# A change to a kernel

A Trainium2 kernel in Tile. Each change is traced through the code before it is run; then its result is given, and at the end why.

## The inputs

From the reference program:

~~~python
D_MODEL = 1024
BATCH = 1
SEQ = 256
DEPTH = 1
MIX_WIDTH = D_MODEL
M_HEADS = 4
M_HEAD_DIM = (MIX_WIDTH // 2) // M_HEADS
M_WIDTH = M_HEADS * M_HEAD_DIM
CONV_WIDTH = 4
CHUNK = 64
D_HEADS = 4
D_HEAD_DIM = (MIX_WIDTH // 2) // (2 * D_HEADS)
D_WIDTH = D_HEADS * 2 * D_HEAD_DIM
Q_BLOCK = 128
P_HEADS = 8
N_KEYS = 128
N_EXPERTS = N_KEYS * N_KEYS
P_TOPK = 16
P_QUERY_DIM = 256
P_HALF = P_QUERY_DIM // 2
TOKEN_BLOCK = 128
EPS = 1e-6
NEG = -1e30
N_HEADS = 8
HEAD_DIM = 64
ATTN_WIDTH = N_HEADS * HEAD_DIM
IDX_HEADS = 8
IDX_DIM = 64
TOPK_MAX = 256
CONV_CH = 512
CONV_WIDTH_2 = 31
D_FF = -(-8 * D_MODEL // (3 * 256)) * 256
N_MOD = 6
_drawn_inputs = setup_inputs
def setup_inputs(seed=0):
    out = dict(first_inputs(seed))
    for name, value in second_inputs(seed + 1).items():
        if name != "x":
            out[name + "_2"] = value
    return out
def setup_inputs(seed=0):
    import zlib
    import numpy as np
    out = dict(_drawn_inputs(seed))
    spreads = {}
    factors = {'norm1_g': 8.0,
     'conv_b': 8.0,
     'mlstm_norm_g': 8.0,
     'lambda_k1': 4.907,
     'lambda_q2': 5.778,
     'lambda_k2': 7.214,
     'diff_norm_g': 8.0,
     'norm2_g': 8.0,
     'peer_sub_keys': 2.794,
     'peer_u': 3.217,
     'peer_v': 2.68,
     'norm_mix_g_2': 4.287,
     'b_dw_2': 8.0,
     'conv_ln_g_2': 24.161,
     'conv_ln_b_2': 25.595,
     'norm_ffn_g_2': 8.0,
     'norm_final_g_2': 7.75}
    for name, (base, spread) in spreads.items():
        noise = np.random.default_rng([zlib.crc32(name.encode()), seed]).standard_normal(out[name].shape)
        drawn = base * np.exp(spread * noise) if base else spread * noise
        out[name] = __import__('jax').numpy.asarray(drawn.astype(out[name].dtype))
    for name, factor in factors.items():
        out[name] = (out[name] * factor).astype(out[name].dtype)
    return out
~~~

## The kernel

This version passes the check below. Parts that the changes do not touch are left out, as marked.

~~~python
import math
from collections import deque
from contextlib import ExitStack
import numpy as np
import concourse.bass as bass
import concourse.bacc as bacc
import concourse.tile as tile
from concourse import mybir
from concourse._compat import with_exitstack
from concourse.bass_utils import run_bass_kernel_spmd as _run
F32 = mybir.dt.float32
F32R = mybir.dt.float32r
BF = mybir.dt.bfloat16
F16 = mybir.dt.float16
U32 = mybir.dt.uint32
I32 = mybir.dt.int32
AF = mybir.ActivationFunctionType
OP = mybir.AluOpType
AX = mybir.AxisListType
PSUM = bass.MemoryType.PSUM
DRAM = bass.MemoryType.DRAM
T = 256
D = 1024
C = D // 128
EPS = 1e-6
LAM_INIT = 0.8 - 0.6 * math.exp(0.0)
MASKED = -1e30
TAKEN = -3e38
NB = 128
NPRE = 68
UTOP = 2
UKEEP = 7
TG = 16
OG = 8
RC = 16
RW = 8
GI = 8
LOADS = 9
SPLITS = 4
GSCALE = 32768.0
FA = 4
CT = "422666666664664654564455666677675764"
DE = (4, 6)
SC = (("s", "s", "a3"), ("s", "s", "a3", "a0", "a1"))
CH = "00001001221103110111101002120011"
FW = 2
PA = 7
HP = "0000001000000000100000000000000001000000"
SMALL = {}
# ... lines 50 to 56 left out
NSMALL = _o
class Kx:
    def __init__(self, ctx, tc, a, order):
        self.tc, self.nc, self.a, self.order = tc, tc.nc, a, order
        p = lambda **kw: ctx.enter_context(tc.tile_pool(**kw))
# ... lines 62 to 73 left out
        self.hi_dve = {k for k, f in zip(order, HP) if f == "1"}
        self.tasks, self.chores = [], deque()
        self.side_cycle, self.side_i = ("s",), 0
    def load(self, n, u):
        if (n, u) in self.seen:
            return
        d = self.a[n]
        u0 = u - u % 2
        k = min(2, d.shape[0] - u0)
        t = self.wraw.tile([128, 2, 1024], F32, name="raw")
        self.nc.sync.dma_start(t[:, :k], d[u0:u0 + k].rearrange("u p f -> p u f"))
        for i in range(k):
            self.raw[n, u0 + i] = t[:, i]
            self.seen.add((n, u0 + i))
    def fill(self, hi=None, lo=None):
        o = self.order
        while self.nload < min(len(o), self.pos + LOADS) and (hi is None or self.pos):
            self.load(*o[self.nload])
            self.nload += 1
        while self.nhi < min(len(o), self.pos + SPLITS + 1 if hi is None else hi):
            k = o[self.nhi]
            t = self.whip.tile([128, 1024], F32R, name="whi")
            if k in self.hi_dve:
                self.nc.vector.tensor_copy(t, self.raw[k])
            else:
                self.nc.scalar.copy(t, self.raw[k])
            self.ready[k] = t
            self.nhi += 1
        while self.nlo < min(len(o), self.pos + SPLITS if lo is None else lo):
            k = o[self.nlo]
            t = self.wlop.tile([128, 1024], F32R, name="wlo")
# ... lines 105 to 109 left out
    def w(self, n, u, fill=True):
        assert self.order[self.pos] == (n, u), (self.order[self.pos], n, u)
        if fill:
            self.fill()
        self.pos += 1
        return self.ready.pop((n, u))
    def tick(self, chores=1):
        for g in list(self.tasks):
            if next(g, self) is self:
                self.tasks.remove(g)
        for _ in range(chores):
            if self.chores:
                self.chores.popleft()()
    def drain(self):
        while self.tasks:
            self.tick(0)
    def main(self):
        return self.mainp.tile([128, 512], F32, name="m")
    def side(self):
        t = self.side_cycle[self.side_i % len(self.side_cycle)]
        self.side_i += 1
        if t == "s":
            return self.sidep.tile([128, 512], F32, name="s")
        return self.accp.tile([128, 512], F32, name=t)
    def bank(self, i):
        return self.accp.tile([128, 512], F32, name=f"a{i}")
    def sm(self, name):
        a, b = SMALL[name]
        return self.small[:, a:b]
    def mm3(self, out, w, x, start, stop):
        mm = self.nc.tensor.matmul
        kw = dict(skip_group_check=True)
        mm(out, w[0], x[0], start=start, stop=False, **kw)
        mm(out, w[0], x[1], start=False, stop=False, **kw)
        mm(out, w[1], x[0], start=False, stop=stop, **kw)
    def chunk(self, w, x, out, nk=8, off=0):
        for k in range(nk):
            s = slice(off + k * 128, off + (k + 1) * 128)
            self.mm3(out, (w[0][:, s], w[1][:, s]), (x[0][:, k], x[1][:, k]), k == 0, k == nk - 1)
    def unit(self, n, u, x):
        w = self.w(n, u)
        p = self.main()[:, :T]
        self.chunk(w, x, p)
        return p
    def units(self, n, u, x, get, fill=True):
        ws = [self.w(n, u, fill), self.w(n, u + 1, False)]
        ps = [get(i)[:, :T] for i in range(2)]
        for k in range(8):
            for w, p in zip(ws, ps):
                s = slice(k * 128, (k + 1) * 128)
                self.mm3(p, (w[0][:, s], w[1][:, s]), (x[0][:, k], x[1][:, k]), k == 0, k == 7)
        return ps
# ... lines 162 to 171 left out
        def step(n):
            if ahead:
                s = slice(n * 128, (n + 1) * 128)
                for w, p in zip(ws, outs):
                    self.mm3(p[:, :T + 2], (w[0][:, s], w[1][:, s]), (hi[:, n], lo[:, n]), n == 0, n == 7)
# ... lines 177 to 206 left out
    def settle_raw(self, i, rstd, t, scale=1.0):
        nc, p = self.nc, self.outs[i]
        b = self.normp.tile([128, 1], F32, name="stb", bufs=6)
        nc.vector.tensor_scalar(b, p[:, T:T + 1], scale, None, op0=OP.mult)
        nc.vector.tensor_tensor(t, p[:, :T], rstd, op=OP.mult)
        return t, b
    def settle(self, i, rstd, out, func=AF.Identity, scale=1.0):
        t, b = self.settle_raw(i, rstd, out, scale)
        self.nc.scalar.activation(t, t, func, bias=b, scale=scale)
    def kunit(self, n, u, x, banks, first, last):
        w = self.w(n, u)
        for i in range(8):
            s = slice(i * 128, (i + 1) * 128)
            self.mm3(banks[i // 2][:, (i % 2) * T:(i % 2 + 1) * T], (w[0][:, s], w[1][:, s]), x,
                     first and i % 2 == 0, last)
    def kpair(self, units, xs, banks, first, last):
        ws = [self.w(n, u, i == 0) for i, (n, u) in enumerate(units)]
        for b in range(4):
            for w, x, f, l in zip(ws, xs, (first, False), (False, last)):
                for i in (2 * b, 2 * b + 1):
                    s = slice(i * 128, (i + 1) * 128)
                    self.mm3(banks[b][:, (i % 2) * T:(i % 2 + 1) * T], (w[0][:, s], w[1][:, s]), x,
                             f and i % 2 == 0, l)
    def split(self, hi, lo, src):
        self.nc.scalar.copy(hi, src)
        self.nc.vector.tensor_tensor(lo, src, hi.bitcast(F32), op=OP.subtract)
    def rsqrt_start(self, v, shape, pool, eps=EPS):
        nc = self.nc
        y = pool.tile(shape, F32, name="rs_y")
        t = pool.tile(shape, F32, name="rs_t", bufs=1)
        nc.scalar.activation(t, v, AF.Ln, bias=self.eps[:shape[0]] if eps else 0.0)
        nc.scalar.activation(y, t, AF.Exp, scale=-0.5)
        return v, y, t, eps
    def rsqrt_end(self, r):
        nc = self.nc
        v, y, t, eps = r
        nc.vector.scalar_tensor_tensor(t, v, eps, y, op0=OP.add, op1=OP.mult)
        nc.vector.scalar_tensor_tensor(t, t, -0.5, y, op0=OP.mult, op1=OP.mult)
        nc.vector.scalar_tensor_tensor(y, t, 1.5, y, op0=OP.add, op1=OP.mult)
        return y
    def rsqrt(self, v, shape, pool, eps=EPS):
        return self.rsqrt_end(self.rsqrt_start(v, shape, pool, eps))
    def row_rstd(self, v, table, eps=EPS):
        r = self.rsqrt_start(v, [128, T], self.normp, eps)
        self.nc.scalar.preload_act_table_set(table)
        return self.rsqrt_end(r)
    def mean_sq(self, ps, x, c, n, pool, mat=None, scale=1.0):
        sq = pool.tile([128, T], F32, name="sq", tag="sq")
        self.nc.scalar.activation(sq, x, AF.Square, scale=scale)
        self.nc.tensor.matmul(ps, self.mean_d if mat is None else mat, sq, start=c == 0, stop=c == n - 1)
    def modulated(self, rstd, gain, shift):
        nc = self.nc
        hi, lo = self.pair()
        ts = []
        self.fill(self.pos + 3, self.nlo)
        for c in range(9):
            if c < 8:
                t = self.normp.tile([128, T], F32, name="mdt", bufs=2)
# ... lines 265 to 274 left out
    def pair(self):
        return [self.normp.tile([128, 8, T], F32R, name=n) for n in ("hi", "lo")]
    def lnexp(self):
        self.nc.scalar.preload_act_table_set("natural_log_exp_and_others")
    def top16(self, groups):
        v = self.nc.vector
        for s, w, val, idx in groups:
            v.max(val[:, 0:8], s)
        for s, w, val, idx in groups:
            v.max_index(idx[:, 0:8], val[:, 0:8], s)
        for s, w, val, idx in groups:
            v.match_replace(w, val[:, 0:8], s, TAKEN)
        for s, w, val, idx in groups:
            v.max(val[:, 8:16], w)
        for s, w, val, idx in groups:
            v.max_index(idx[:, 8:16], val[:, 8:16], w)
    def mod_chunk(self, i, u, w, pool):
        junk = pool.tile([128, 1024], BF, name="junk", bufs=1)
        self.nc.vector.scalar_tensor_tensor(junk, w, 0.5, self.silu_c[i], op0=OP.mult, op1=OP.mult,
                                            accum_out=self.mod[i][:, u:u + 1])
    def mod_chores(self, seq, pool, ahead, queue, first=None):
        raw = {}
        def load(j, queue=queue):
            if j < len(seq):
                i, u = seq[j]
                raw[j] = pool.tile([128, 1024], F32, name="mraw", tag="mraw", bufs=ahead)
                queue.dma_start(raw[j], self.c_rows(i) if u is None else self.a[("ada_w", "w_ada")[i]][u])
        def one(j):
            i, u = seq[j]
            if u is None:
                self.silu_c[i] = pool.tile([128, D], F32, name="silu", bufs=1)
                self.silu_vec(i, raw.pop(j))
            else:
                self.mod_chunk(i, u, raw.pop(j), pool)
            load(j + ahead)
# ... lines 310 to 312 left out
    def mod_bias(self, i, c0, c1):
        m = self.mod[i]
        b = self.sm("ada_b" if i == 0 else "b_ada")
        self.nc.vector.tensor_tensor(m[:, c0:c1], m[:, c0:c1], b[:, c0:c1], op=OP.add)
    def make_gain(self, j, scale, g):
        o = self.gain[:, 8 * j:8 * j + 8]
        self.nc.vector.scalar_tensor_tensor(o, scale, 1.0, g, op0=OP.add, op1=OP.mult)
        return o
    def c_rows(self, i):
        c = self.a[("c", "c_2")[i]]
        return bass.AP(tensor=c.tensor, offset=c.offset, ap=[[0, 128], [1, D]])
    def silu_vec(self, i, c):
        nc, t = self.nc, self.silu_c[i]
        nc.scalar.activation(t, c, AF.Tanh, scale=0.5)
        nc.vector.scalar_tensor_tensor(t, t, 1.0, c, op0=OP.add, op1=OP.mult)
    def setup(self):
        nc, a, const = self.nc, self.a, self.const
        self.eps = const.tile([128, 1], F32, name="eps")
        nc.vector.memset(self.eps, EPS)
        self.one = const.tile([128, 1], F32, name="one")
        nc.vector.memset(self.one, 1.0)
        self.mean_d = const.tile([128, 128], F32, name="mean_d")
        nc.vector.memset(self.mean_d, 1.0 / D)
        self.gain = const.tile([128, 32], F32, name="gain")
        self.mean_c = const.tile([128, 128], F32, name="mean_c")
        nc.vector.memset(self.mean_c, 1.0 / 512)
        io = const.tile([128, 128], F32, name="io")
        nc.gpsimd.iota(io, pattern=[[1, 128]], base=0, channel_multiplier=-1, allow_small_or_imprecise_dtypes=True)
        self.ident = const.tile([128, 128], F32, name="ident")
        nc.vector.tensor_scalar(self.ident, io, 0.0, None, op0=OP.is_equal)
        self.cmask = const.tile([128, 128], F32, name="cmask")
        nc.vector.tensor_scalar(self.cmask, io, 0.0, MASKED, op0=OP.is_gt, op1=OP.mult)
    def setup_rows(self, pool):
        nc = self.nc
        self.rowone = pool.tile([128, 4, 4], F32, name="rowone")
        nc.vector.memset(self.rowone, 0.0)
        self.rowmean = pool.tile([128, 4, 4], F32, name="rowmean")
# ... lines 350 to 353 left out
        self.sel = pool.tile([4, 4, 128], F32, name="sel")
# ... lines 355 to 357 left out
        self.zrow = pool.tile([4, T], F32, name="zrow")
        nc.vector.memset(self.zrow, 0.0)
        self.orow = pool.tile([4, T], F32, name="orow")
        nc.vector.memset(self.orow, 1.0)
    def token_major(self, n, x, dst, chores, each=None):
        ps = [self.bank(0), self.bank(1)]
        for u in range(4):
            w = self.w(n, u)
            for i in range(2):
                k = 2 * u + i
                for tt in range(2):
                    s = slice(tt * 128, (tt + 1) * 128)
                    m = slice(i * 512, (i + 1) * 512)
                    self.mm3(ps[tt], (x[0][:, k, s], x[1][:, k, s]), (w[0][:, m], w[1][:, m]), k == 0, k == 7)
                if each:
                    each(k)
            if u < 3:
                self.tick(next(chores))
        for tt in range(2):
            self.nc.scalar.copy(dst[:, tt], ps[tt])
        self.tick(next(chores))
    def block1_mix(self):
        nc, tc, a = self.nc, self.tc, self.a
        self.mod = [self.const.tile([128, 48], F32, name=f"mod{i}") for i in range(2)]
        mt = self.mod[0]
        with ExitStack() as ctx:
            big = ctx.enter_context(tc.tile_pool(name="b1", bufs=1))
            tmp = ctx.enter_context(tc.tile_pool(name="b1t", bufs=2))
# ... lines 386 to 388 left out
            craw = tmp.tile([128, D], F32, name="mraw", bufs=2)
            nc.sync.dma_start(craw, self.c_rows(0))
            self.silu_c[0] = tmp.tile([128, D], F32, name="silu", bufs=1)
# ... lines 392 to 394 left out
            held = [big.tile([128, 8, T + 2], F32, name=f"hold{j}") for j in range(4)]
            hold = [t.rearrange("p k t -> p (k t)")[:, :2048].rearrange("p (u f) -> p u f", u=2) for t in held]
            wg = big.tile([128, 8, 36], F32, name="wgate")
            lq = big.tile([128, 4, 64], F32, name="lq")
            def sc_load(j):
                t = self.wraw.tile([128, 2, 1024], F32, name="raw")
                nc.sync.dma_start(t, pair(8 + 2 * j))
                return t
# ... lines 403 to 431 left out
            xs = big.tile([128, 8, T], F32, name="xs", tag="yhi")
            wgh = big.tile([128, 8, 36], F32R, name="wgate_h")
            wgl = big.tile([128, 8, 36], F32R, name="wgate_l")
            self.split(wgh, wgl, wg)
            def scaled(j):
                for c in range(2 * j, min(2 * j + 2, 8)):
                    nc.vector.scalar_tensor_tensor(xs[:, c], self.x[:, c], gn[:, c:c + 1], rstd,
                                                   op0=OP.mult, op1=OP.mult)
# ... lines 440 to 458 left out
            R = lambda n: big.tile([4, T], F32, name=n)
# ... lines 460 to 462 left out
            acol = big.tile([128, 2, 4], F32, name="acol")
            gr = self.side()
            def gate(k):
                self.mm3(gr[:36, :T], (wgh[:, k], wgl[:, k]), (hi[:, k], lo[:, k]), k == 0, k == 7)
            def gates():
# ... lines 468 to 485 left out
                nc.vector.tensor_copy(acol, p[:, :8].rearrange("p (s h) -> p s h", s=2))
            self.token_major("w_mv", h, vm, iter([0] * 4), gate)
            self.chores.extend(self.mod_chores([(0, u) for u in range(16, 40)], tmp, 2, nc.sync))
            self.tasks.append(gates())
            self.tick(0)
            qk = [heads(hold[1][:, i]) for i in range(2)]
            cw, cb = self.sm("conv_w"), self.sm("conv_b")
            nT, so = (heads(hold[2][:, i]) for i in range(2))
            yhi = big.tile([128, 8, T], F32R, name="yhi", tag="yhi")
            ylo = big.tile([128, 8, T], F32R, name="ylo")
            rden = self.bank(2)
            def conv(p, ch, dst):
                ac = tmp.tile([128, T], F32, name="cacc", bufs=2)
                nc.scalar.activation(ac, p, AF.Identity, scale=cw[:, ch * 4 + 3:ch * 4 + 4], bias=cb[:, ch:ch + 1])
                for d in range(1, 4):
                    nc.vector.scalar_tensor_tensor(ac[:, d:], p[:, :T - d], cw[:, ch * 4 + 3 - d:ch * 4 + 4 - d],
                                                   ac[:, d:], op0=OP.mult, op1=OP.add)
                yield
                th = tmp.tile([128, T], F32, name="cth")
                nc.scalar.activation(th, ac, AF.Tanh, scale=0.5)
                yield
                nc.vector.scalar_tensor_tensor(dst, th, 1.0, ac, op0=OP.add, op1=OP.mult)
            def mlstm(hd):
# ... lines 509 to 514 left out
                Dw = tmp.tile([128, 2, T], F32, name="Dw", bufs=2)
# ... lines 516 to 545 left out
                sq = tmp.tile([128, T], F32, name="sq1", tag="sq")
                nc.scalar.copy(nT[:, hd], pn[:, :T])
                nc.scalar.activation(sq, nT[:, hd], AF.Square)
                yield
                nc.tensor.matmul(rden[:4, T:], self.rowmean[:, hd], sq, start=False, stop=hd == 3,
# ... lines 551 to 564 left out
                hg = big.tile([128, 4], F32, name="hg")
                nc.vector.tensor_scalar(hg, self.sm("mlstm_norm_g"), 0.5, None, op0=OP.mult)
                yield
                for i in range(4):
# ... lines 569 to 571 left out
                    nc.tensor.matmul(pb, self.sel[:, i], rd, start=True, stop=True)
                    nc.vector.scalar_tensor_tensor(nT[:, i], nT[:, i], hg[:, i:i + 1], pb, op0=OP.mult, op1=OP.mult)
            ch = iter([int(n) for n in CH])
            self.side_cycle = SC[0]
            for u in range(8):
                p = self.unit("w_mqk", u, h)
                self.tasks.append(conv(p, (u % 2) * 4 + u // 2, qk[u % 2][:, u // 2]))
                if u % 2 == 1:
                    self.tasks.append(mlstm(u // 2))
                self.tick(next(ch))
            lam = big.tile([128, 2], F32, name="lam")
            lj = tmp.tile([128, T], F32, name="lj", tag="sq")[:, :64]
# ... lines 584 to 587 left out
            nlam = big.tile([128, 1], F32, name="nlam")
            nc.vector.tensor_tensor(nlam, lam[:, 1:2], lam[:, 0:1], op=OP.subtract)
            nc.vector.tensor_scalar(nlam, nlam, LAM_INIT, None, op0=OP.subtract)
            dg = big.tile([128, 1], F32, name="dg")
            nc.vector.tensor_scalar(dg, self.sm("diff_norm_g"), 1.0 - LAM_INIT, None, op0=OP.mult)
            self.token_major("w_dv", h, vd, ch)
            qd, oT = (heads(hold[3][:, i]) for i in range(2))
            kd = [big.tile([128, 2, T], F32, name=f"kd{i}") for i in range(2)]
# ... lines 596 to 598 left out
            def diff(hd, tt):
                ns = 128 * (tt + 1)
                t0 = tt * 128
                yield
                if tt:
                    yield
                p = self.side().rearrange("p (a s) -> p a s", a=2)
                for i in range(2):
                    nc.tensor.matmul(p[:, i, :ns], qd[:, hd, t0:t0 + 128], kd[hd % 2][:, i, :ns],
                                     start=i == 0, stop=True, skip_group_check=True)
                S = tmp.tile([128, 2, T], F32, name="S", bufs=3)
                mx = tmp.tile([128, 2], F32, name="mx", bufs=4)
                Z = tmp.tile([128, 2], F32, name="Z", bufs=4)
                nc.vector.tensor_tensor(S[:, :, t0:ns], p[:, :, t0:ns],
                                        self.cmask[:, None].to_broadcast([128, 2, 128]), op=OP.add)
                if tt:
                    nc.scalar.copy(S[:, :, :t0], p[:, :, :t0])
                nc.vector.tensor_reduce(mx, S[:, :, :ns], axis=AX.X, op=OP.max, negate=True)
                yield
                for i in range(2):
                    nc.scalar.activation(S[:, i, :ns], S[:, i, :ns], AF.Exp, bias=mx[:, i:i + 1],
                                         accum_out=Z[:, i:i + 1])
                yield
                nc.vector.reciprocal(Z, Z)
                nc.vector.tensor_tensor(Z[:, 1:2], Z[:, 1:2], nlam, op=OP.mult)
                nc.scalar.mul(S[:, 1, :ns], S[:, 1, :ns], Z[:, 1:2])
                nc.vector.scalar_tensor_tensor(S[:, 0, :ns], S[:, 0, :ns], Z[:, 0:1], S[:, 1, :ns],
                                               op0=OP.mult, op1=OP.add)
                yield
                pt = self.side()
                for s in range(tt + 1):
                    nc.tensor.transpose(pt[:, s * 128:(s + 1) * 128], S[:, 0, s * 128:(s + 1) * 128], self.ident)
                aT = tmp.tile([128, 2, 128], F32, name="aT", bufs=2)
                nc.scalar.copy(aT[:, :tt + 1], pt[:, :ns].rearrange("p (s t) -> p s t", t=128))
                yield
                po = self.side()
                for s in range(tt + 1):
                    nc.tensor.matmul(po[:, :128], vd[:, s, hd * 128:(hd + 1) * 128], aT[:, s],
                                     start=s == 0, stop=s == tt)
                nc.scalar.copy(oT[:, hd, t0:t0 + 128], po[:, :128])
            osq = heads(hold[0][:, 0])
            def diff_end(hs, wait):
                for _ in range(wait):
                    yield
                sq = [osq[:, i] for i in hs]
                for i, q in zip(hs, sq):
                    nc.scalar.activation(q, oT[:, i], AF.Square)
                yield
                pr = self.side()
                for i, q in zip(hs, sq):
                    nc.tensor.matmul(pr[:4, :T], self.rowmean[:, i], q, start=i == hs[0], stop=i == hs[-1])
                yield
                f = self.rsqrt(pr[:4, :T], [4, T], tmp)
                yield
                for i in hs:
                    pb = self.side()[:, :T]
                    nc.tensor.matmul(pb, self.sel[:, i], f, start=True, stop=True)
                    od = tmp.tile([128, T], F32, name="od")
                    nc.vector.scalar_tensor_tensor(od, oT[:, i], dg, pb, op0=OP.mult, op1=OP.mult)
                    self.split(yhi[:, 4 + i], ylo[:, 4 + i], od)
            for u in range(8):
                p = self.unit("w_dqk", u, h)
                hd = u // 2
                if u % 2 == 0:
                    nc.scalar.mul(qd[:, hd], p, 0.125)
                else:
                    for i in range(2):
                        r = slice(64 * i, 64 * i + 64)
                        nc.scalar.copy(kd[hd % 2][r, i], p[r])
                    self.tasks += [diff(hd, 0), diff(hd, 1)]
                self.tick(next(ch))
            self.tasks += [diff_end((0, 1, 2), DE[0]), diff_end((3,), DE[1])]
            for u in range(4):
                p = self.unit("w_mo", u, h)
                nc.scalar.activation(so[:, u], p, AF.Tanh, scale=0.5)
                self.tick(next(ch))
                nc.vector.scalar_tensor_tensor(nT[:, u], so[:, u], 1.0, nT[:, u], op0=OP.add, op1=OP.mult)
                self.split(yhi[:, u], ylo[:, u], nT[:, u])
            self.lnexp()
            self.side_cycle = ("s",)
            banks = [self.bank(i) for i in range(4)]
            for k in range(4):
                self.kunit("w_out", k, (yhi[:, k], ylo[:, k]), banks, k == 0, False)
                self.tick(next(ch))
            for k in range(4, 6):
                self.kunit("w_out", k, (yhi[:, k], ylo[:, k]), banks, False, False)
                self.tick(next(ch))
            self.drain()
            while self.chores:
# ... lines 688 to 690 left out
            gn = self.make_gain(1, mt[:, 32:40], self.sm("norm2_g"))
            self.kpair([("w_out", k) for k in (6, 7)], [(yhi[:, k], ylo[:, k]) for k in (6, 7)], banks, False, True)
            xg = [big.tile([128, 8, T + 2], F32R, name=f"xg{j}", tag=f"hold{2 + j}") for j in range(2)]
            sq = heads(hold[1].rearrange("p u f -> p (u f)"))
# ... lines 695 to 697 left out
    def peer(self):
# ... lines 699 to 701 left out
        big = ctx.enter_context(tc.tile_pool(name="pb", bufs=1))
        actp = ctx.enter_context(tc.tile_pool(name="pact", bufs=NPRE + 1))
        drp = ctx.enter_context(tc.tile_pool(name="pdr", bufs=1, space=DRAM))
        c1 = ExitStack()
        pz = c1.enter_context(tc.tile_pool(name="pz", bufs=1))
        ig = pz.tile([128, 2, T, 2], F16, name="ig")
# ... lines 708 to 710 left out
        pk = c2.enter_context(tc.tile_pool(name="pk", bufs=1))
        c2a = ExitStack()
        pkk = c2a.enter_context(tc.tile_pool(name="pkk", bufs=1))
        keys = pkk.tile([128, 16, 128], F32, name="keys")
# ... lines 715 to 717 left out
        qp0 = pk.tile([128, 2, T], F32, name="qp0")
# ... lines 719 to 721 left out
        for i in range(2):
            acts[i] = actp.tile([128, T], F32, name="act")
            self.settle(2 + i, rstd, acts[i], AF.Gelu)
        gd = drp.tile([128, T // TG, 128, TG], F32, name="gd")
        def U(b):
            p = self.unit("peer_u", b, h)
            acts[b] = t = actp.tile([128, T], F32, name="act")
            nc.scalar.activation(t, p, AF.Gelu)
        pre = deque(range(2, NPRE))
        with c2:
            pkt = c2a.enter_context(tc.tile_pool(name="pkt", bufs=2))
            sx = [pk.tile([128, 8, 2, 16], U32, name=f"sx{i}") for i in range(2)]
            fx = [pk.tile([128, 8, 16], U32, name=f"fx{i}") for i in range(2)]
            fv = [pk.tile([128, 8, 16], F32, name=f"fv{i}") for i in range(2)]
            pick = pk.tile([128, 16, 8, 16], BF, name="pick")
            identb = pk.tile([128, 128], BF, name="identb")
            nc.scalar.copy(identb, self.ident)
            def topk(hd, qp):
                ps = [self.side(), self.side()]
# ... lines 741 to 745 left out
                sv_ = [pkt.tile([128, 2, 16], F32, name=f"sv{i}") for i in range(2)]
                grp = []
                for tt in range(2):
                    for i in range(2):
                        w = pkt.tile([128, 128], F32, name=f"tkw{tt}{i}", bufs=1)
                        grp.append((ps[tt][:, i * 128:(i + 1) * 128], w, sv_[tt][:, i], sx[tt][:, hd, i]))
                self.top16(grp)
                yield
                grp = []
                for tt in range(2):
                    cf = pkt.tile([128, 80], F32, name=f"cand{tt}", bufs=1)
# ... lines 757 to 762 left out
                    w = pkt.tile([128, 80], F32, name=f"cw{tt}", bufs=1)
                    grp.append((cf, w, fv[tt][:, hd], fx[tt][:, hd]))
                self.top16(grp)
            self.tasks.append(topk(0, qp0))
            for hd in range(1, 8):
                qp = pkt.tile([128, 2, T], F32, name="qp", bufs=2)
                if hd == 1:
                    for i, p in enumerate(self.units("w_query", 2, h, lambda i: self.bank(2 + i), False)):
                        nc.scalar.copy(qp[:, i], p)
                        self.tick()
                for i in range(2 if hd > 1 else 0):
                    p = self.unit("w_query", 2 * hd + i, h)
                    nc.scalar.copy(qp[:, i], p)
                    self.tick()
                self.tasks.append(topk(hd, qp))
                if hd == 3:
# ... lines 779 to 788 left out
            pf_ = c2.enter_context(tc.tile_pool(name="pf", bufs=1))
            pft = c2.enter_context(tc.tile_pool(name="pft", bufs=2))
            posT = pf_.tile([128, 2, T], F32, name="posT")
            sxT = pf_.tile([128, 2, T], BF, name="sxT")
            def finish():
                g = [pf_.tile([128, 8, 16], F32, name=f"g{tt}") for tt in range(2)]
                pf = [pf_.tile([128, 2, 8, 16], F32, name=f"pf{tt}") for tt in range(2)]
                sxf = [pf_.tile([128, 2, 8, 16], F32, name=f"sxf{tt}") for tt in range(2)]
# ... lines 797 to 800 left out
                for tt in range(2):
                    pi = pft.tile([128, 2, 8, 16], U32, name="pi")
# ... lines 803 to 805 left out
                    rm = pft.tile([128, 2, 8, 16], F32, name="rm")
# ... lines 807 to 809 left out
                    gm = pft.tile([128, 8, 16], F32, name="gm")
# ... lines 811 to 816 left out
                for tt in range(2):
                    gz = pft.tile([128, 8], F32, name="gz")
# ... lines 819 to 836 left out
                slot = pf_.tile([128, T], F32, name="slot")
# ... lines 838 to 841 left out
                for a0 in range(0, 16, FA):
                    cur = []
                    for a in range(a0, a0 + FA):
# ... lines 845 to 847 left out
                        t = pft.tile([128, 2 * T], BF, name="hit", bufs=2 * FA)
# ... lines 849 to 866 left out
        with ExitStack() as c3:
            pg = c3.enter_context(tc.tile_pool(name="pg", bufs=1))
            pgt = c3.enter_context(tc.tile_pool(name="pgt", bufs=2))
            iob = pg.tile([128, 128], F16, name="iob")
# ... lines 871 to 874 left out
            def spread(c):
                if c < T // RC:
                    sh = [128, 2, RC * 2, RW]
                    rep[c] = t = pgt.tile(sh, F16, name="rep")
                    s = ig[:, :, c * RC:(c + 1) * RC].rearrange("p k t j -> p k (t j)")
                    nc.scalar.copy(t, s[:, :, :, None].to_broadcast(sh))
            def onehots(og):
# ... lines 882 to 886 left out
                o = pgt.tile([128, OG, 2, 128], F16, name="o")
                go = pgt.tile([128, OG, 2, 128], F16, name="go")
# ... lines 889 to 897 left out
            for og in range(T // OG):
# ... lines 899 to 901 left out
                if og % (TG // OG) == 0:
                    stg = pgt.tile([128, 128, TG], F32, name="stg")
# ... lines 904 to 917 left out
        with ExitStack() as c4:
            pv = c4.enter_context(tc.tile_pool(name="pv", bufs=2))
            seq = [(0, None)] + [(0, u) for u in range(40, 48)] + [(1, None)] + [(1, u) for u in range(48)]
            gts = {}
            def gload(i):
                if i * GI < NB:
                    gts[i] = gt = pv.tile([128, 8 * (T + 2)], F32, name="gt")[:, :8 * T].rearrange(
                        "p (g e) -> p g e", g=T // TG)
                    (nc.gpsimd if i < 2 else nc.scalar).dma_start(gt, gd[:, :, i * GI:(i + 1) * GI].rearrange("p g i t -> p g (i t)"))
            wts = {}
            def w_mult(b):
                if b >= NB:
                    return
                t = acts[b]
                gv = gts[b // GI][:, :, (b % GI) * TG:(b % GI + 1) * TG]
                tv = t.rearrange("p (g t) -> p g t", t=TG)
                nc.vector.tensor_tensor(tv, tv, gv, op=OP.mult)
                if b % GI == GI - 1:
                    gload(b // GI + 2)
            def w_hi(b):
                if b < NB:
                    wts[b] = pv.tile([128, T], F32R, name="wh", bufs=4)
                    nc.scalar.copy(wts[b], acts[b])
            def w_lo(b):
                if b < NB:
                    wl = pv.tile([128, T], F32R, name="wl", bufs=3)
                    nc.vector.tensor_tensor(wl, acts.pop(b), wts[b].bitcast(F32), op=OP.subtract)
                    wts[b] = (wts[b], wl)
# ... lines 946 to 970 left out
            f2 = pv.tile([128, 8], F32, name="f2", bufs=1)
            nc.vector.scalar_tensor_tensor(f2, fg, 1.0 / D, fg, op0=OP.mult, op1=OP.mult)
            fmean = pv.tile([128, 8, 128], F32, name="fmean", tag="mraw", bufs=2)
# ... lines 974 to 982 left out
            xg = [pv.tile([128, 8, T + 2], F32R, name=f"xg{j}", tag="gt") for j in range(2)]
            self.ps_x = self.residual(banks, mt[:, 40:48],
                                      [actp.tile([128, T], F32, name="act") for _ in range(9)], fmean,
                                      ([("w_u", i) for i in range(4)], gn, m1[:, 0:8], xg))
            self.v1 = self.normp.tile([128, T], F32, name="v1")
            nc.scalar.copy(self.v1, self.ps_x[:, :T])
            ms = actp.tile([128, T], F32, name="act")
# ... lines 990 to 993 left out
    def block2(self):
# ... lines 995 to 997 left out
        with ExitStack() as ctx:
            big = ctx.enter_context(tc.tile_pool(name="b2", bufs=1))
            tmp = ctx.enter_context(tc.tile_pool(name="b2t", bufs=2))
# ... lines 1001 to 1004 left out
            dw = big.tile([128, 124], F32, name="dw")
            nc.scalar.mul(dw, self.sm("w_dw"), 0.5)
            bd = self.sm("b_dw")
            hlb = big.tile([128, 4], F32, name="hlb")
            nc.scalar.mul(hlb, self.sm("conv_ln_b"), 0.5)
            hgm = big.tile([128, 8], F32, name="hgm")
            nc.scalar.mul(hgm, mt[:, 16:24], 0.5)
            qi = big.tile([128, 4, T], F32, name="qi", tag="qi")
            ki = big.tile([128, 2, T], F32, name="ki")
            nc.gpsimd.memset(ki[64:, 0], 0.0)
            nc.gpsimd.memset(ki[:64, 1], 0.0)
            wic = big.tile([128, 2, 8], F32, name="wic")
            score = big.tile([128, 2, T], F32, name="score")
            dist = big.tile([128, 2, T], F32, name="dist")
            nc.gpsimd.iota(dist, pattern=[[128, 2], [-1, T]], base=0, channel_multiplier=1,
                           allow_small_or_imprecise_dtypes=True)
            wiT = big.tile([8, T], F32, name="wiT")
            def weights():
                yield
                p = self.side()
                for tt in range(2):
                    nc.tensor.transpose(p[:, tt * 8:tt * 8 + 8], wiT[:, tt * 128:(tt + 1) * 128], self.ident[:8, :8])
                nc.vector.tensor_copy(wic, p[:, :16].rearrange("p (a b) -> p a b", a=2))
            def index(c, tt):
# ... lines 1029 to 1035 left out
                rl = tmp.tile([128, 2, T], F32, name="rl")
# ... lines 1037 to 1045 left out
            def select():
# ... lines 1047 to 1053 left out
                for r in range(8):
                    m8 = [tmp.tile([128, 8], F32, name=f"m8{tt}") for tt in range(2)]
# ... lines 1056 to 1071 left out
            PAD = 30
            z = big.tile([128, 4, PAD + T], F32, name="z")
            nc.gpsimd.memset(z[:, :, :PAD], 0.0)
            zc = big.tile([128, 4, T], F32, name="zc")
            zb = []
            def tap(c, k):
                w = dw[:, c * 31 + k:c * 31 + k + 1]
                zp = zb[c % 2][:, (c // 2) * T:(c // 2 + 1) * T]
                if k == 0:
                    nc.vector.tensor_scalar(zp, z[:, c, 0:T], w, bd[:, c:c + 1], op0=OP.mult, op1=OP.add)
                else:
                    nc.vector.scalar_tensor_tensor(zp, z[:, c, k:k + T], w, zp, op0=OP.mult, op1=OP.add)
            done = []
            lg, lb = self.sm("conv_ln_g"), self.sm("conv_ln_b")
            def ln():
# ... lines 1087 to 1094 left out
                sq = big.tile([128, 4, T], F32, name="lsq", tag="qi")
# ... lines 1096 to 1108 left out
                th = big.tile([128, 4, PAD + T], F32, name="lth", tag="z")[:, :, :T]
# ... lines 1110 to 1115 left out
                ch = big.tile([128, 4, PAD + T], F32R, name="ch", tag="z")[:, :, :T]
                nc.scalar.copy(ch, zc)
                yield
                cl = big.tile([128, 4, T], F32R, name="cl", tag="qi")
# ... lines 1120 to 1127 left out
            for c in range(4):
                sg = tmp.tile([128, T], F32, name="sg")
# ... lines 1130 to 1166 left out
            q2 = big.tile([128, 4, T], F32, name="q2", tag="q2")
            k2 = [big.tile([128, 2, T], F32, name=f"k2_{i}") for i in range(4)]
# ... lines 1169 to 1171 left out
            v2 = big.tile([128, 2, 512], F32, name="v2")
            gates = big.tile([128, 16, T], F32, name="gates")
            aT2 = big.tile([128, 4, T], F32, name="aT2")
            ah = big.tile([128, 4, T], F32R, name="ah")
            al = big.tile([128, 4, T], F32R, name="al")
            def attn(hp, tt):
# ... lines 1178 to 1180 left out
                S = tmp.tile([128, 2, T], F32, name="S2", bufs=4)
                mx = tmp.tile([128, 2], F32, name="mx2", bufs=4)
                Z = tmp.tile([128, 2], F32, name="Z2", bufs=4)
# ... lines 1184 to 1196 left out
                aT = tmp.tile([128, 2, 2, 128], F32, name="aTt", bufs=3)
# ... lines 1198 to 1265 left out
            xg = [big.tile([128, 8, T + 2], F32R, name=f"xg{j}") for j in range(2)]
# ... lines 1267 to 1272 left out
        with ExitStack() as ctx:
            big = ctx.enter_context(tc.tile_pool(name="f2", bufs=1))
            tmp = ctx.enter_context(tc.tile_pool(name="f2t", bufs=5))
            rstd = self.row_rstd(self.ps_x[:, :T], "exp_and_others")
            h = self.modulated(rstd, gn, mt[:, 24:32])
            hgf = big.tile([128, 8], F32, name="hgf")
            nc.scalar.mul(hgf, mt[:, 40:48], 0.5)
            nf = a["w_ffn_out"].shape[0]
            fg = big.tile([128, 2, 512], F32, name="fg")
            act = {}
            def ffn_out(j):
                self.kunit("w_ffn_out", j, act.pop(j), banks, j == 0, j == nf - 1)
            raw = [[tmp.tile([128, T], F32, name=f"st{k}", bufs=2) for k in range(3)] for _ in range(2)]
            bias = []
            for j in range(2):
                t, b = self.settle_raw(2 * j, rstd, raw[j][0])
                bias.append((b, self.settle_raw(2 * j + 1, rstd, raw[j][1])[1]))
                self.fill(self.pos + 4 + j, self.pos + 4 + j)
                half = self.normp.tile([128, 1], F32, name="stb", bufs=6)
                nc.vector.tensor_scalar(half, b, 0.5, None, op0=OP.mult)
                nc.scalar.activation(raw[j][2], t, AF.Tanh, bias=half, scale=0.5)
                nc.scalar.activation(t, t, AF.Identity, bias=b)
            self.fill(self.pos + 6, self.pos + 6)
            for j in range(nf):
                sa = tmp.tile([128, T], F32, name="sa")
                if j < 2:
                    p, q, th = raw[j]
                else:
                    if j == 2:
                        p, q = self.units("w_ffn_in", 4, h, lambda i: self.side(), False)
                    else:
                        p = self.unit("w_ffn_in", 2 * j, h)
                    th = sa
                    nc.scalar.activation(th, p, AF.Tanh, scale=0.5)
                nc.vector.scalar_tensor_tensor(sa, th, 1.0, p, op0=OP.add, op1=OP.mult)
                if j > 2:
                    q = self.unit("w_ffn_in", 2 * j + 1, h)
                if j < 2:
                    nc.vector.scalar_tensor_tensor(sa, q, bias[j][1], sa, op0=OP.add, op1=OP.mult)
                else:
                    nc.vector.tensor_tensor(sa, q, sa, op=OP.mult)
                act[j] = tuple(tmp.tile([128, T], F32R, name=n) for n in ("fh", "fl"))
                self.split(*act[j], sa)
                if j == 3:
                    banks = [self.bank(i) for i in range(4)]
                if j == 2:
                    self.fill()
# ... lines 1320 to 1329 left out
            z = big.tile([128, 2, 2, 512], F32, name="z")
            ss = [big.tile([128, 2], F32, name=f"ss{i}") for i in range(2)]
# ... lines 1332 to 1338 left out
            for i in range(2):
                for tt in range(2):
                    junk = tmp.tile([128, 512], F32, name="junk", bufs=2)
                    nc.scalar.activation(junk, tok[tt][i], AF.Square, scale=1.0 / 32, accum_out=ss[i][:, tt:tt + 1])
            for tt, i in ((0, 0), (1, 0), (0, 1)):
                nc.vector.tensor_tensor(z[:, tt, i], tok[tt][i], fg[:, i], op=OP.mult)
            ms = tmp.tile([128, 2], F32, name="ms")
# ... lines 1346 to 1356 left out
def unit_order():
    o = []
    add = lambda n, us: o.extend((n, u) for u in us)
    add("w_mv", range(4))
    add("w_mqk", range(8))
    add("w_dv", range(4))
    add("w_dqk", range(8))
    add("w_mo", range(4))
# ... lines 1365 to 1389 left out
def body(ctx, tc, a, out):
    ctx.enter_context(tc.manual_schedule())
    kx = Kx(ctx, tc, a, unit_order())
    kx.out = out
    kx.x = kx.const.tile([128, 8, T], F32, name="x")
    kx.small = kx.const.tile([128, NSMALL], F32, name="small")
    kx.block1_mix()
    kx.peer()
    kx.block2()
def _cols(w):
    k, n = w.shape
    return w.reshape(k // 128, 128, n // 128, 128).transpose(2, 1, 0, 3).reshape(n // 128, 128, k)
def _vec(v):
    return v.reshape(-1, 128).T
def prepare(**i):
    i = {k: np.asarray(v) for k, v in i.items()}
    w = i["w_in"][0]
    o = {}
    mq, mk, mv, mo, mi, mf, dq, dk, dv = np.split(
        w, [512, 1024, 1536, 2048, 2052, 2056, 2568, 3080], axis=1)
    def inter(a, b):
        a, b = _cols(a), _cols(b)
        return np.stack([a, b], axis=1).reshape(-1, 128, a.shape[2])
    def tokmaj(a):
        return a.reshape(4, 2, 128, 512).transpose(0, 2, 1, 3).reshape(4, 128, 1024)
    def half(a):
        return a.reshape(4, 128, 4, 2, 128).transpose(2, 1, 3, 0, 4).reshape(4, 128, 1024)
# ... lines 1417 to 1422 left out
    o["w_gate"] = g.reshape(8, 128, 36).transpose(1, 0, 2)
    o["w_dqk"], o["w_dv"] = inter(dq, dk), tokmaj(dv)
    o["w_mqk"], o["w_mv"], o["w_mo"] = inter(mq, mk), tokmaj(mv), _cols(mo)
    o["w_out"] = i["w_out"][0].reshape(8, 128, 1024)
    o["lam"] = np.concatenate([i["lambda_q1"], i["lambda_k1"], i["lambda_q2"], i["lambda_k2"]], axis=0)
# ... lines 1428 to 1431 left out
    w = i["w_in_2"][0]
    q, k, v, qi, ki, wi, ua, ug, ga, gb = np.split(
        w, [512, 1024, 1536, 2048, 2112, 2120, 2632, 3144, 4168], axis=1)
    o["w_qi"] = _cols(np.concatenate([qi, ki, wi, np.zeros((D, 56), np.float32)], axis=1))
# ... lines 1436 to 1444 left out
    def put(name, v):
        a, b = SMALL[name]
        s[:v.shape[0], a:b] = v
# ... lines 1448 to 1467 left out
def build(arrays, dbg=()):
    nc = bacc.Bacc("TRN2", target_bir_lowering=False, num_devices=1)
    a = {n: nc.dram_tensor("in_" + n, v.shape, mybir.dt.from_np(v.dtype), kind="ExternalInput").ap()
         for n, v in arrays.items()}
    out = nc.dram_tensor("out_y", [T // 128, 128, D], F32, kind="ExternalOutput").ap()
    a["dbg"] = {n: nc.dram_tensor("out_" + n, s, F32, kind="ExternalOutput").ap() for n, s in dbg}
    with tile.TileContext(nc) as tc:
        body(tc, a, out)
    if not nc.is_finalized():
        nc.finalize()
    return nc
def kernel(**inputs):
    arrays = prepare(**inputs)
    nc = build(arrays)
    r = _run(nc, [{"in_" + n: v for n, v in arrays.items()}], core_ids=[0])
    y = r.results[0]["out_y"]
    return np.ascontiguousarray(y).reshape(1, T, D)
~~~

## The check

Each version is built for the chip and then run in the instruction-level simulator with its race detector on. The run must end, and the outputs must be finite and agree with the reference within bounds. A version can fail by a data race, a semaphore race, a deadlock, NaN or inf, wrong values, a read of memory that it has not written, or a refusal by the build. The simulator fills memory that was never written with NaN and refuses most reads of bytes that still belong to an earlier tile. Tile gives a tile its slot at its first write; tiles of one tag take their slots in the order in which the code first writes them, while other ready work may be reordered; a deadlock over slots is found when the kernel is built.

## Change 1, to the kernel above

~~~diff
--- before.py
+++ after.py
@@ -42,7 +42,7 @@
 CT = "422666666664664654564455666677675764"
 DE = (4, 6)
 SC = (("s", "s", "a3"), ("s", "s", "a3", "a0", "a1"))
-CH = "00001001221103110111101002120011"
+CH = "000101010102010020111211122210"
 FW = 2
 PA = 7
 HP = "0000001000000000100000000000000001000000"
@@ -573,12 +573,36 @@
                     nc.vector.scalar_tensor_tensor(nT[:, i], nT[:, i], hg[:, i:i + 1], pb, op0=OP.mult, op1=OP.mult)
             ch = iter([int(n) for n in CH])
             self.side_cycle = SC[0]
+            vb = [self.bank(0), self.bank(1)]
+            def values(u):
+                w = self.w("w_dv", u)
+                for i in range(2):
+                    for tt in range(2):
+                        s, m = slice(tt * 128, (tt + 1) * 128), slice(i * 512, (i + 1) * 512)
+                        k = 2 * u + i
+                        self.mm3(vb[tt], (hi[:, k, s], lo[:, k, s]), (w[0][:, m], w[1][:, m]), k == 0, k == 7)
+                if u == 3:
+                    for tt in range(2):
+                        nc.scalar.copy(vd[:, tt], vb[tt])
+            def so_unit(u):
+                p = self.unit("w_mo", u, h)
+                nc.scalar.activation(so[:, u], p, AF.Tanh, scale=0.5)
+            def y_head(u):
+                nc.vector.scalar_tensor_tensor(nT[:, u], so[:, u], 1.0, nT[:, u], op0=OP.add, op1=OP.mult)
+                self.split(yhi[:, u], ylo[:, u], nT[:, u])
             for u in range(8):
                 p = self.unit("w_mqk", u, h)
                 self.tasks.append(conv(p, (u % 2) * 4 + u // 2, qk[u % 2][:, u // 2]))
                 if u % 2 == 1:
-                    self.tasks.append(mlstm(u // 2))
+                    last = mlstm(u // 2)
+                    self.tasks.append(last)
                 self.tick(next(ch))
+                if 0 < u < 5:
+                    values(u - 1)
+                elif 4 < u < 7:
+                    so_unit(u - 5)
+                if 0 < u < 7:
+                    self.tick(next(ch))
             lam = big.tile([128, 2], F32, name="lam")
             lj = tmp.tile([128, T], F32, name="lj", tag="sq")[:, :64]
             for i in range(2):
@@ -590,7 +614,6 @@
             nc.vector.tensor_scalar(nlam, nlam, LAM_INIT, None, op0=OP.subtract)
             dg = big.tile([128, 1], F32, name="dg")
             nc.vector.tensor_scalar(dg, self.sm("diff_norm_g"), 1.0 - LAM_INIT, None, op0=OP.mult)
-            self.token_major("w_dv", h, vd, ch)
             qd, oT = (heads(hold[3][:, i]) for i in range(2))
             kd = [big.tile([128, 2, T], F32, name=f"kd{i}") for i in range(2)]
             for i in range(2):
@@ -667,19 +690,22 @@
                         nc.scalar.copy(kd[hd % 2][r, i], p[r])
                     self.tasks += [diff(hd, 0), diff(hd, 1)]
                 self.tick(next(ch))
+                if u < 6:
+                    next(last, None)
             self.tasks += [diff_end((0, 1, 2), DE[0]), diff_end((3,), DE[1])]
-            for u in range(4):
-                p = self.unit("w_mo", u, h)
-                nc.scalar.activation(so[:, u], p, AF.Tanh, scale=0.5)
+            for u in (2, 3):
+                so_unit(u)
                 self.tick(next(ch))
-                nc.vector.scalar_tensor_tensor(nT[:, u], so[:, u], 1.0, nT[:, u], op0=OP.add, op1=OP.mult)
-                self.split(yhi[:, u], ylo[:, u], nT[:, u])
+                y_head(u - 2)
+                y_head(u)
             self.lnexp()
             self.side_cycle = ("s",)
             banks = [self.bank(i) for i in range(4)]
             for k in range(4):
                 self.kunit("w_out", k, (yhi[:, k], ylo[:, k]), banks, k == 0, False)
                 self.tick(next(ch))
+                if k:
+                    self.tick(0)
             for k in range(4, 6):
                 self.kunit("w_out", k, (yhi[:, k], ylo[:, k]), banks, False, False)
                 self.tick(next(ch))
@@ -1358,10 +1384,13 @@
     o = []
     add = lambda n, us: o.extend((n, u) for u in us)
     add("w_mv", range(4))
-    add("w_mqk", range(8))
-    add("w_dv", range(4))
+    light = [("w_dv", i) for i in range(4)] + [("w_mo", i) for i in range(2)]
+    for u in range(8):
+        add("w_mqk", (u,))
+        if 0 < u < 7:
+            o.append(light[u - 1])
     add("w_dqk", range(8))
-    add("w_mo", range(4))
+    add("w_mo", (2, 3))
     add("w_out", range(8))
     pre = deque(range(NPRE))
     for hd in range(8):
~~~

### Trace

1. Hunks in order.
   - `CH`: 32 characters become 30; chore counts per tick only.
   - mqk loop: `vb = [self.bank(0), self.bank(1)]` (PSUM tags a0, a1); new `values(u)` (w_dv into vb, then `vd`), `so_unit(u)` (w_mo into an "m" tile, then `so`), `y_head(u)` (`nT`, `yhi`, `ylo`). `last` names the newest mlstm generator; six extra ticks.
   - `self.token_major("w_dv", h, vd, ch)` goes, with its four ticks.
   - dqk loop: `next(last, None)` for u < 6.
   - mo loop: units 2 and 3 only, two ticks, two `y_head` each.
   - w_out loop: an extra `tick(0)` for k = 1, 2, 3.
   - `unit_order`: interleaves w_mqk, w_dv and w_mo.

2. Does `assert self.order[self.pos] == (n, u)` hold? After w_mv (positions 0 to 3) the order is m0, m1, dv0, m2, dv1, m3, dv2, m4, dv3, m5, mo0, m6, mo1, m7. The loop runs `unit(w_mqk,0)`; at u=1 m1 then `values(0)`; at u=4 m4 then `values(3)`; at u=5 m5 then `so_unit(0)`; at u=6 m6 then `so_unit(1)`; at u=7 m7 alone. Then dqk 0..7, mo 2, 3 and w_out. Every call matches.

3. Does `ch` run dry? Demand: 8 in the loop, 6 extra, 8 in dqk, 2 in mo, 4 and 2 in w_out, 30 in all. The string "0001010101" + "0201002011" + "1211122210" has 30. The old demand is 8+4+8+4+4+2 = 30 against 32 characters, so the old string carried two the printed calls never take; `kpair` for w_out 6 and 7 takes no tick, which fits two leftovers. Chores left over are emptied by `while self.chores:` before `mt[:, 32:40]` is read. No shortage among printed calls.

4. Can the raw loads block on slots? One raw tile holds units 2j and 2j+1, and interleaving spreads a pair. A tile is loaded when a unit comes within pos+9 and is finished with at the lo split, which runs up to pos+4. At the moment of loading, positions pos+3 to pos+8 are live. Positions: M01 {4,5}, D01 {6,8}, M23 {7,9}, D23 {10,12}, M45 {11,13}, O01 {14,16}, M67 {15,17}, then dqk pairs from 18. Window 5–10: M01, D01, M23, D23, four. Window 8–13: D01, M23, D23, M45, four. Window 13–18: M45, O01, M67, Q01, four. Window 17–22: M67, Q01, Q23, Q45, four. Plain consecutive pairs with an odd start also need four (a half, two whole, a half). The demand on slots does not exceed what consecutive pairs already reach.

5. The a0/a1 banks. vb is first written in `values(0)` with `k == 0` as start; k runs 0..7 over four calls, start on k=0, stop on k=7. Each vb tile is a whole bank, so the start flag clears only its own group's bits; the Trainium skill's PSUM page says the clear covers the whole 2 KiB bank of the output. Who else uses a0 or a1 while vb is open (u=1 to 4)? `side_cycle = SC[0]` is ("s","s","a3"); `rden` is a2; `unit` uses "m". The earlier w_mv tiles were copied out by `token_major`. SC[1] would bring a0 and a1, but no printed line assigns it; diff sides run after `values(3)` has emitted `nc.scalar.copy(vd[:, tt], vb[tt])`. The middle of mlstm is left out, so whether it takes `bank(0)` is not visible; nothing printed does.

6. Operands of `values`: stationary `hi[:, k, s]` [128,128], moving `w[0][:, m]` [128,512], both F32R, output [128,512] F32, one bank. The same matmuls in the same k order as `token_major`. `hi` and `lo` are the names `gate` already reads, so written. `vd` is read first in `diff`, step 6 or 7 of tasks appended in the dqk loop, after the copies.

7. Early writes of `so`: `so` is `hold[2][:, 1]`, a half separate from `nT` in `hold[2][:, 0]`. Printed readers are only `y_head`. `so_unit(0)`, `(1)` at u=5, 6 and `(2)`, `(3)` later all precede their `y_head`: after mo 2, heads 0 and 2; after mo 3, heads 1 and 3. All four `yhi[:, 0..3]` are emitted before `kunit` k=0.

8. Is `nT` final before `y_head(0)`? Formerly mlstm(3) got 1 tick at u=7, 4 in token_major, 8 in dqk, 1 in mo: 14 steps. Now 1 + 8 + 6 + 1 = 16. Enough if 14 was. A generator finished by `next(last, None)` is removed at the next tick, since `next(g, self)` returns self; exhausted calls return None harmlessly.

9. Does mlstm(3) overtake mlstm(2), whose sum also goes into `rden`? mlstm(2) is appended at u=5 and has 5 steps after the u=7 tick; `last` has 1. After dqk u=0: 6 and 3; u=1: 7, 5; u=2: 8, 7; u=3: 9, 9; and, if mlstm(2) still runs then, u=4: 10, 11; u=5: 11, 13. So, if mlstm(2) has that many steps, step 11 of `last` precedes step 11 of mlstm(2), and step 12 of `last` follows mlstm(2)'s step 11. The finalisation would read `rden` short only if the rden matmul fell in step 12 or later, or in step 11 with the read in that same step. The matmul is followed by left-out lines, then a `yield`, then the final loop, all within 14 steps. The yields inside mlstm are partly left out, so this is a risk without a printed failure.

10. mlstm spacing: mlstm(0), (1), (2), (3) are now four ticks apart rather than two, so `Dw` with bufs=2 is less pressed at first; `last` closes on mlstm(2), giving two, which two slots cover. Conv and its mlstm still step on the same ticks, and gates keeps its offset of one tick, so conv to mlstm order is kept. conv step 1 still reads its "m" tile in the tick straight after `unit`.

11. diff and diff_end. diff(3,1) needs 7 steps, one at dqk u=7, so oT[3] lands on tick 6 after. `diff_end((3,),6)` squares on its step 7: after it. `diff_end((0,1,2),4)` writes yhi[4..6] on step 8. Ticks before `kunit` k=4: mo 2, k=0 one, k=1, 2, 3 two each, 9 in total. 9 ≥ 8, so yhi[4], yhi[5] are emitted first; `drain()` covers k=6, 7.

12. Final banks: `banks` is first written at `kunit` 0, after two mo ticks. diff(3,1) is then at step 3, whose `p = self.side()` is read by the mask add and the copy inside that step; later sides are "s". `pr` is held over one yield (tick 6 to 7) with no other side allocated in between. No old a-tag tile stays open.

13. Weighing: order, tick counts, bank use and data order all close on printed lines. The riskiest new access is the `vb` pair in a0/a1 held open across four units, closed by SC[0] naming only "s" and "a3" and by the copies in `values(3)`; behind it stands the possible overtaking of mlstm(2) in step 9, whose lines are partly hidden. The forecast is a pass.

Verdict before the run: it passes the check (chance of passing: 79 in 100).

### Result

The version passed the check. It also gave the right result on a Trainium2 chip.

## Why change 1 passed

A near version read memory that it had not written, or went out of bounds:

~~~text
RuntimeError: Attempt to read data for sbuf tensor yhi_392 (id: 98) accessed memory that's potentially conflicting with
  - xs_209 (line 432, id: 57)
~~~

From that version to this one:

~~~diff
--- before.py
+++ after.py
@@ -705,4 +705,6 @@
                 self.kunit("w_out", k, (yhi[:, k], ylo[:, k]), banks, k == 0, False)
                 self.tick(next(ch))
+                if k:
+                    self.tick(0)
             for k in range(4, 6):
                 self.kunit("w_out", k, (yhi[:, k], ylo[:, k]), banks, False, False)
~~~

The deciding place is the count of ticks between the `diff_end` tasks and the w_out loop. `diff_end((0, 1, 2), DE[0])` waits 4 yields, squares on step 5, forms `pr` on 6, takes the rsqrt on 7, and only on step 8 runs `self.split(yhi[:, 4 + i], ylo[:, 4 + i], od)`. `kunit` with k=4 reads `yhi[:, 4]`.

The change cuts the mo loop from four ticks to two. The near version then had 2 + 4 = 6 ticks before k=4, and 7 before k=5, so neither column had been written. Both `yhi` and `xs` carry `tag="yhi"`. The unwritten bytes therefore still belonged to `xs`, and the message names exactly that pair, `yhi` against `xs`. That the read was the k=4 one is likely; the message gives no index.

The added `if k:` / `self.tick(0)` gives k=1, 2 and 3 a second tick: 2 + 1 + 2 + 2 + 2 = 9. The splits fall on the eighth, k=3's first, one tick before k=4 is issued. The kernel before the change had 4 + 4 = 8, just enough. Column 7 follows on the tenth tick, and `self.drain()` precedes `kpair` in any case.

The rule, that a read must be emitted after the write of its bytes, comes from the message and the stated check. For a read and the write of the same tile, Tile here derives the wait only from code already written.

The trace in hindsight. Step 11 decided it: 9 ticks against step 8, the margin the near version lacked.

Step 10 is false in "Conv and its mlstm still step on the same ticks". `next(last, None)` steps the last mlstm alone. After dqk u=0 it has done 3 steps while its conv has done 2, and that conv writes `dst` on step 3, in the tick of u=1. The order is kept only if mlstm does not need that half by its step 3, which rests on left-out lines.

Step 13 ranks `vb` riskiest; the near run points to `yhi`.

Steps 5, 8, 9 and 10 rested on left-out mlstm lines. The result settles for this version that the possible `rden` overtaking of step 9 and the conv order did no harm.

To carry over. When a change removes ticks from a loop that also advances generator tasks, recount the steps each task needs before its output is read, and compare them with the ticks left before that read.
